# A change to a kernel

A Trainium2 kernel in raw Bass. Each change is traced through the code before it is run; then its result is given, and at the end why.

## The inputs

From the reference program:

~~~python
D_MODEL = 1024
BATCH = 1
SEQ = 512
DEPTH = 1
CTX_LEN = 256
GRID_W = 64
N_MIXERS = 2
EPS = 1e-6
N_MOD = 6
HG_EXPAND = 128
HG_HEADS = D_MODEL // HG_EXPAND
HG_DV = D_MODEL // HG_HEADS
HG_CHUNK = 64
N_HG_PROJ = 5
POOL_WINDOWS = (2, 4, 8, 16)
POOL_GROUPS = len(POOL_WINDOWS)
POOL_GDIM = D_MODEL // POOL_GROUPS
N_EXPERTS = 16
N_EXPERT_GROUPS = 4
EXPERTS_PER_GROUP = N_EXPERTS // N_EXPERT_GROUPS
TOP_K = 2
D_EXPERT = 256
DEPTH_2 = 2
CHUNK = 64
N_CONV_LAYERS = (DEPTH_2 + 1) // 2
N_GDN_LAYERS = DEPTH_2 // 2
CONV_WIDTH = 3
GDN_HEADS = 8
GDN_HEAD_DIM = D_MODEL // GDN_HEADS
GDN_QK_DIM = GDN_HEADS * GDN_HEAD_DIM
GDN_V_DIM = GDN_HEADS * GDN_HEAD_DIM
GDN_CONV_WIDTH = 4
GDN_IN_DIM = 2 * GDN_QK_DIM + 2 * GDN_V_DIM + 2 * GDN_HEADS
N_GROUPS = 8
EXPERTS_PER_GROUP_2 = 8
N_EXPERTS_2 = N_GROUPS * EXPERTS_PER_GROUP_2
D_EXPERT_2 = D_MODEL // 4
D_SHARED = D_MODEL // 2
MOE_BLOCK = 128
NORM_EPS = 1e-6
_drawn_inputs = setup_inputs
def setup_inputs(seed=0):
    out = dict(first_inputs(seed))
    for name, value in second_inputs(seed + 1).items():
        if name != "x":
            out[name + "_2"] = value
    return out
def setup_inputs(seed=0):
    import zlib
    import numpy as np
    out = dict(_drawn_inputs(seed))
    spreads = {}
    factors = {'ctx': 27.267,
     'c_ctx': 6.793,
     'hg_lb_bwd': 2.975,
     'gdn_norm_w_2': 14.11,
     'moe_group_b_2': 5.052,
     'moe_expert_b_2': 5.57,
     'hg_lb_fwd': 4.157}
    for name, (base, spread) in spreads.items():
        noise = np.random.default_rng([zlib.crc32(name.encode()), seed]).standard_normal(out[name].shape)
        drawn = base * np.exp(spread * noise) if base else spread * noise
        out[name] = __import__('jax').numpy.asarray(drawn.astype(out[name].dtype))
    for name, factor in factors.items():
        out[name] = (out[name] * factor).astype(out[name].dtype)
    return out
~~~

## The kernel

This version passes the check below. Parts that the changes do not touch are left out, as marked.

~~~python
F = 1024
NTOK = 512
NCTX = 256
EPS = 1e-6
def program(nc, I, out, dump=None, trace=None):
    import concourse.bass as bass
    from concourse import mybir
    from contextlib import ExitStack
    f32 = mybir.dt.float32
    i32 = mybir.dt.int32
    ACT = mybir.ActivationFunctionType
    ALU = mybir.AluOpType
    AX = mybir.AxisListType.X
    PH = ['start']
    ctx = ExitStack()
    ctx.__enter__()
    def sb(name, shape, dt=f32):
        return ctx.enter_context(nc.sbuf_tensor(name, shape, dt))
    def sem(name):
        return ctx.enter_context(nc.semaphore(name))
    class Queue:
        def __init__(self, name, chained):
            self.sem, self.n, self.ops, self.chained, self.first = sem(name), 0, [], chained, []
            self.outer = []
        def put(self, fn, waits=(), mark=True):
            waits = list(waits) + self.first
            self.first = []
# ... lines 28 to 34 stand in the diff
                self.n += 1
                self.ops[-1][2] = (self.sem, 1)
            return (self.sem, self.n)
        def begin(self):
            self.last()
            self.outer.append((self.ops, self.n))
            self.ops = []
        def end(self, over):
            self.last()
            outer, before = self.outer.pop()
            made = [(self.sem, before, self.n - before)] if self.n > before else []
            def dmas(ops):
# ... lines 47 to 54 stand in the diff
    PEQ, VEQ, ACQ, GPQ = Queue("s_pe", False), Queue("s_ve", True), Queue("s_ac", True), Queue("s_gp", True)
    SPQ = Queue("s_sp", False)
    QS = (SPQ, PEQ, VEQ, GPQ, ACQ)
    class Dma:
        def __init__(self, name, queue, n, once=False):
            self.q, self.sems, self.n, self.once = queue, [sem(f"{name}{i}") for i in range(n)], 0, once
        def put(self, fn, waits=()):
            s = self.sems[self.n % len(self.sems)]
            turn = self.n // len(self.sems)
            self.n += 1
            waits = list(waits) + ([(s, 16 * turn)] if turn else [])
            if self.q.chained and self.q.n:
# ... lines 67 to 73 stand in the diff
            return [(s, 16 * ((self.n - i + k - 1) // k)) for i, s in enumerate(self.sems) if self.n > i]
    RINGN = 8
    RD = Dma("d_ring", SPQ, RINGN)
    LD = Dma("d_ld", SPQ, 12)
    AD = Dma("d_act", ACQ, 8)
    GD = Dma("d_gp", GPQ, 8)
    def V(fn, *w):
        return VEQ.put(fn, w)
    def A(fn, *w):
        return ACQ.put(fn, w)
    def G(fn, *w):
        return GPQ.put(fn, w)
    def mm(o, l, r, st, sp, *w):
        PEQ.put(lambda e: e.matmul(o, l, r, start=st, stop=sp), w, mark=None)
    def tr(o, i, *w):
        PEQ.put(lambda e: e.transpose(o, i, ident[:, :]), w, mark=None)
    def act(o, i, f, *w, **kw):
        return A(lambda e: e.activation(o, i, f, **kw), *w)
    def tables():
        ACQ.put(lambda e: e.preload_act_table_set("natural_log_exp_and_others"), mark=False)
    def tt(Q, o, a, b, op, *w):
        return Q(lambda e: e.tensor_tensor(o, a, b, op), *w)
    def ts(Q, o, a, s1, s2, op0, op1, *w):
        if s2 is None:
            return Q(lambda e: e.tensor_scalar(o, a, s1, None, op0), *w)
        return Q(lambda e: e.tensor_scalar(o, a, s1, s2, op0, op1), *w)
    def stt(o, a, s, b, op0, op1, *w):
        return V(lambda e: e.scalar_tensor_tensor(o, a, s, b, op0, op1), *w)
    def red(o, a, op, *w):
        return V(lambda e: e.tensor_reduce(o, a, AX, op), *w)
    def cp(Q, o, a, *w):
        return Q(lambda e: e.tensor_copy(o, a), *w)
    def barrier():
        marks = [q.last() for q in (PEQ, VEQ, ACQ, GPQ)] + LD.marks() + AD.marks() + GD.marks()
        for q in (PEQ, VEQ, ACQ, GPQ):
            q.first = q.first + [m for m in marks if m[1]]
        return marks
    ring = sb("ring", [128, RINGN * 2048])
    ar = sb("arena", [128, 32256])
    ident, ones, triS, b64 = (sb(n, [128, 128]) for n in ("ident", "ones", "triS", "b64"))
    mf = sb("mf", [128, 128])
    mfi, mbi = sb("mfi", [128, 128], i32), sb("mbi", [128, 128], i32)
    mbc, mbsc, idc = (sb(n, [128, 64]) for n in ("mbc", "mbsc", "idc"))
    levc = [sb(f"lev{n}", [128, 64]) for n in (8, 16, 32, 64)]
    smask = sb("smask", [128, 768])
    iota = sb("iota", [128, 128])
# ... lines 120 to 125 stand in the diff
    mod2 = sb("mod2", [128, 96])
    nrm = sb("nrm", [128, 64])
    small = sb("small", [128, 256])
    lbc = sb("lbc", [128, 80])
    vec = sb("vec", [128, 432])
    PS = ctx.enter_context(nc.psum_tensor("PS", [128, 8, 512], f32))
    def view(off, *shape):
        n = 1
        for s in shape:
            n *= s
        v = ar[:, off:off + n]
        if len(shape) == 1:
            return v
        names = "abcd"[:len(shape)]
        return v.rearrange(f"p ({' '.join(names)}) -> p {' '.join(names)}", **dict(zip(names, shape)))
    def bc(a, *shape):
        return a.to_broadcast([a.shape[0], *shape])
    class Bank:
        def __init__(self, i):
            self.i, self.ap, self.free = i, PS[:, i, :], (VEQ.sem, 0)
# ... lines 146 to 149 left out
        def get(self):
            self.n += 1
            return self.which[(self.n - 1) % len(self.which)]
    allb = Banks(banks)
    EXTRA = {8: 14336, 9: 29768}
    class Unit:
        done = None
    class Ring:
        def __init__(self, slots, held):
            self.slots, self.n, self.held = slots, 0, held
        def load(self, src, k, reg=None):
# ... lines 161 to 166 left out
            waits = [lambda: before.done] if before else []
            dst = u.ap
            u.ready = RD.put(lambda e: e.dma_start(dst, src(e) if callable(src) else src), waits)
            return u
        def cols(self, w, c0):
            return self.load(w[:, c0:c0 + 256].rearrange("(k p) n -> p k n", p=128), 8)
    R = Ring(list(range(RINGN)), {})
    RA = Ring([6, 7], R.held)
    def fill(o, v):
        return G(lambda e: e.memset(o, v))
    def sel(o, i, pattern, base, cm, op=ALU.is_ge, fillv=0.0):
        return G(lambda e: e.affine_select(out=o, in_=i, pattern=pattern, compare_op=op, fill=fillv,
                                           base=base, channel_multiplier=cm))
    fill(ident[:, :], 0.0)
# ... lines 181 to 187 stand in the diff
        sel(v, ones[:, :].rearrange("p (j b) -> p j b", b=b), [[-b, 128 // b], [0, b]], 0, 1)
        return sel(v, v, [[b, 128 // b], [0, b]], b - 1, -1)
    mb, mbs, *lev = (view(256 + 128 * i, 128) for i in range(6))
    blockmask(b64, 64)
    sel(mf[:, :], b64[:, :], [[1, 128]], 0, -1)
    sel(mb[:, :], b64[:, :], [[-1, 128]], 0, 1)
    sel(mbs[:, :], b64[:, :], [[-1, 128]], -1, 1)
    G(lambda e: e.tensor_copy(mfi[:, :], mf[:, :]))
    G(lambda e: e.tensor_copy(mbi[:, :], mb[:, :]))
    for m, b in zip(lev, (8, 16, 32, 64)):
        blockmask(m, b)
    for i in (3, 2, 1):
        tt(G, lev[i][:, :], lev[i][:, :], lev[i - 1][:, :], ALU.subtract)
    for o, m in zip((mbc, mbsc, idc, *levc), (mb, mbs, ident, *lev)):
        for half in (slice(0, 64), slice(64, 128)):
# ... lines 203 to 212 left out
    consts = GPQ.last()
    crep = [view(15104 + 256 * i, 8, 32) for i in range(2)]
    stage = view(16384, 4, 128)
    z0 = V(lambda e: e.memset(stage, 0.0))
    rows = lambda v: v.rearrange("(r p) -> r p", p=128)
    loads = []
    def stage_in(j, r, src):
        loads.append(LD.put(lambda e: e.dma_start(stage[r:r + src.shape[0], j, :], src), [z0]))
    BM, N1, N2, LF, LB, CC = 0, 48, 56, 64, 80, 96
    stage_in(0, BM, rows(I["b_mod"][0]))
    stage_in(0, N1, rows(I["norm1_g"][0]))
    stage_in(0, N2, rows(I["norm2_g"][0]))
    stage_in(0, LF, I["hg_lb_fwd"].rearrange("a (r p) -> (a r) p", p=128))
    stage_in(0, LB, I["hg_lb_bwd"].rearrange("a (r p) -> (a r) p", p=128))
    stage_in(0, CC, rows(I["c"][0]))
    stage_in(0, CC + 8, rows(I["c_ctx"]))
    stage_in(0, CC + 16, rows(I["c_2"][0]))
    stage_in(1, 0, I["ada_b_2"].rearrange("a (r p) -> (a r) p", p=128))
    stage_in(1, 96, I["conv_w_2"][0].rearrange("a (r p) -> (a r) p", p=128))
    stage_in(2, 0, I["gdn_conv_w_2"][0].rearrange("a (r p) -> (a r) p", p=128))
    stage_in(3, 0, I["norm_w_2"].rearrange("a b (r p) -> (a b r) p", p=128))
# ... lines 234 to 240 stand in the diff
    tables()
    zc = [V(lambda e, o=o: e.memset(o, 0.0)) for o in crep][-1]
    cp(V, crep[0][:, :, 0:2], sc[:, 0:16].rearrange("p (v k) -> p k v", k=8), silu_c, zc)
    crep_done = cp(V, crep[1][:, :, 0], sc[:, 16:24])
    ROWV = {}
    at = 0
    vl = []
    for name, src in (("gnorm", I["hg_gnorm"][0]), ("gdn_norm", I["gdn_norm_w_2"][0]), ("rb", I["router_b"]),
                      ("gb0", I["moe_group_b_2"][0]), ("eb0", I["moe_expert_b_2"][0]),
                      ("gb1", I["moe_group_b_2"][1]), ("eb1", I["moe_expert_b_2"][1]),
                      ("alog", I["gdn_a_log_2"][0]), ("dt", I["gdn_dt_bias_2"][0])):
        n = src.shape[0]
        ROWV[name] = vec[:, at:at + n]
        vl.append(LD.put(lambda e, o=ROWV[name], s=src: e.dma_start(o, s.partition_broadcast(128))))
        at += n
    V(lambda e: e.memset(small[:, 128:129], 0.0), *vl, b0.free)
    PH[0] = 'mod1'
# ... lines 258 to 260 left out
    mread = [(PEQ.sem, 0)] * 2
    def mod_unit(w, u, which, nv, bias, dest, turn, ring_):
        un = ring_.cols(w, 256 * u)
        b = turn.get()
        for r_ in range(2):
            for j in range(4):
                mm(b.ap[32 * j:32 * j + 32, 0:256], crep[which][:, 4 * r_ + j, :], un.ap[:, 4 * r_ + j, :],
                   r_ == 0, r_ == 1, un.ready, crep_done, b.free)
        un.done = PEQ.last()
        i = mcount[0] % 2
        mcount[0] += 1
        b.free = j = act(mrows[i], b.ap[:, 0:256], ACT.Copy, un.done, mread[i])
        mod_flush()
        mpend.append(lambda: mod_turn(i, j, u, nv, bias, dest, turn))
    def mod_flush():
        while mpend:
            mlast[0] = mpend.pop()()
        return mlast[0]
    def mod_turn(i, j, u, nv, bias, dest, turn):
        b = turn.get()
        for f in range(2):
            tr(b.ap[:, f * 128:(f + 1) * 128], mrows[i][:, f * 128:(f + 1) * 128], j, b.free)
        mread[i] = pk = PEQ.last()
        t3 = mtmp[:, 0:2 * nv].rearrange("p (f v) -> p f v", v=nv)
        b.free = red(t3, b.ap[:, 0:256].rearrange("p (f j v) -> p f v j", j=4, v=32)[:, :, 0:nv, :], ALU.add, pk)
        return tt(V, dest[:, 2 * u:2 * u + 2, :], t3, bc(bias[:, 2 * u:2 * u + 2].unsqueeze(2), 2, nv), ALU.add)
    m1 = mod1[:, :].rearrange("p (f v) -> p f v", v=2)
    m2 = [mod2[:, 48 * i:48 * i + 48] for i in range(2)]
    PH[0] = 'norm1'
    xl = view(20480, 4, F)
# ... lines 291 to 305 stand in the diff
        return rsqrt(dst[:, 0:len(tiles)], n, ACQ.last())
    def rsqrt(s, n, *w):
        act(s, s, ACT.Ln, *w, scale=1.0 / n, bias=epsc[:, 0:1])
        return act(s, s, ACT.Exp, scale=-0.5)
    rs = small[:, 64:80]
    r = rstd_of(rs, [xc[:, t, :] for t in range(2)] + [xl[:, t, :] for t in range(4)], F, view(19456, F), jc, jl)
# ... lines 312 to 317 stand in the diff
        for t in range(2):
            tr(b.ap[:, t * 128:(t + 1) * 128], xc[:, t, k * 128:(k + 1) * 128], xn_done, b.free)
        for t in range(4):
            tr(b2.ap[:, t * 128:(t + 1) * 128], xl[:, t, k * 128:(k + 1) * 128], b2.free)
        pk = PEQ.last()
        b.free = ts(V, hT[:, k, 0:256], b.ap[:, 0:256], ABS1[:, k:k + 1], ABS1[:, 8 + k:9 + k], ALU.mult, ALU.add, pk)
        b2.free = act(hT[:, k, 256:768], b2.ap, ACT.Identity, pk, ab1, scale=ABS1[:, 16 + k:17 + k], bias=ABS1[:, 24 + k:25 + k])
    nd, la, lbm, lt = (lbc[:, 16 * i:16 * i + 16] for i in range(4))
    for d, c0 in enumerate((LF, LB)):
        tt(V, nd[:, 8 * d:8 * d + 8], colA[:, c0 + 8:c0 + 16], colA[:, c0:c0 + 8], ALU.subtract)
    j = VEQ.last()
    act(lt, nd, ACT.Abs, j)
    act(lt, lt, ACT.Exp, scale=-1.0)
    j = act(lt, lt, ACT.Ln, bias=ones[:, 0:1])
    ts(V, la, nd, 0.0, None, ALU.max, None)
    tt(V, la, la, lt, ALU.add, j)
    tt(V, lbm, la, nd, ALU.subtract)
    ts(V, la, la, -1.0, None, ALU.mult, None)
    ts(V, lbm, lbm, -1.0, None, ALU.mult, None)
    barrier()
    PH[0] = 'vg'
    w_in = I["hg_w_in"][0]
    v = view(6144, 6, F)
    sg = view(12288, 4, F)
    og = view(16384, 4, F)
    for u in range(4):
        un = R.cols(w_in, F + 256 * u)
# ... lines 345 to 352 left out
        un.done = pk
# ... lines 354 to 358 left out
        zd.append(GD.put(lambda e, o=o[ne * c_:, :], p=p: e.dma_start(
            o.rearrange("(t p) d -> p t d", p=p), bc(zrow[0:p].unsqueeze(1), o.shape[0] // p, F)), [zr]))
    P0 = 20480
    qt_, kt_, kd, qcz = [], [], [], []
    for o in (P0, 12288):
        qt_.append(view(o, 512))
        kt_.append(view(o + 512, 512))
        kd.append(view(o + 1024, 768))
        qcz.append(view(o + 1792, 8, 128))
    kdz = view(P0 + 2816, 12, 128)
    scT = [view(P0 + 4352, 4, 128), view(P0 + 4864, 4, 128)]
    Sall = view(P0 + 5376, 8, 128)
    Stm = view(P0 + 6400, 2, 128)
    qT = view(P0 + 6656, 512)
    T = [view(P0 + 7168 + 768 * i, 768) for i in range(6)]
    assert P0 + 7168 + 768 * 6 <= 32256
# ... lines 375 to 380 stand in the diff
    def step(g):
        next(g, None)
    def proj(it):
        h, d = it // 2, it % 2
        if it % 4 == 0:
            hgu["q"] = R.cols(w_in, 128 * h)
            hgu[0] = R.cols(w_in, 2 * F + 128 * h)
            hgu[1] = R.cols(w_in, 3 * F + 128 * h)
        off = 128 * (h % 2)
        un = hgu[d]
        for k in range(8):
            mm(banks[1].ap, un.ap[:, k, off:off + 128], hT[:, k, 256:768], k == 0, k == 7, un.ready, banks[1].free)
        yield
        for k in range(8):
            mm(banks[2].ap[:, 0:256], un.ap[:, k, off:off + 128], hT[:, k, 0:256], k == 0, k == 7, banks[2].free)
        un.done = PEQ.last()
# ... lines 397 to 451 left out
    def body(it):
        h, d = it // 2, it % 2
        i = it % 2
        hc = slice(128 * h, 128 * h + 128)
# ... lines 456 to 461 left out
        pk = PEQ.last()
# ... lines 463 to 471 left out
        ba.free = k1 = cp(V, kz[64:128, 0:4, 1, :], a4[64:128])
        act(kz[0:64, 4:6, 0, :], b4[0:64], ACT.Copy, pk)
        bb.free = k2 = act(kz[64:128, 4:6, 1, :], b4[64:128], ACT.Copy)
        m, o, src = (mfi, mbi)[d], scT[d], bs.ap.rearrange("p (t c) -> p t c", c=128)
        bs.free = sco = V(lambda e, o=o, m=m, src=src: e.copy_predicated(o, bc(m[:, :].unsqueeze(1), 4, 128), src), ps_)
# ... lines 477 to 479 left out
        for s0 in (0, 4, 8):
# ... lines 481 to 485 left out
            for x_, n in enumerate(part):
                s_ = s0 + x_
                kv = b.ap[:, x_ * 128:(x_ + 1) * 128]
                if s_ < 3:
                    dst = Stm[:, s_ % 2, :]
                else:
                    dst = Sall[:, s_ - 3 if d == 0 else 10 - s_, :]
                if s_ == 0:
                    st = cp(V, dst, kv, pk, pe)
                else:
                    st = stt(dst, prev, dec[i][:, n:n + 1], kv, ALU.mult, ALU.add, pk, M_["dec", it], pe)
                prev = dst
            b.free = st
        M_["st", it] = st
        yield
        b = pb.get()
        for p in range(4):
            o = b.ap[:, p * 128:(p + 1) * 128]
            mm(o, scT[d][:, p, :], v[:, 2 + p, hc], True, False, sco, b.free)
            for n in (2 * p, 2 * p + 1):
                mm(o, qcz[i][:, n, :], Sall[:, n, :], False, n % 2 == 1, st, *made)
        M_["pe", it] = pk = PEQ.last()
        yield
        b3 = b.ap.rearrange("p (t c) -> p t c", c=128)
# ... lines 510 to 516 stand in the diff
        for _ in range(n):
            i, u = ada.pop(0)
            if i < 0:
                mod_unit(I["w_mod"][0], u, 0, 2, colA[:, BM:BM + 48], m1, pb, RA)
            else:
                mod_unit(I["ada_w_2"][i], u, 1, 1, colB[:, 48 * i:48 * i + 48], m2[i].unsqueeze(2), pb, RA)
    PH[0] = 'hgrn'
    R.slots, R.n = [0, 1, 2, 3, 4, 5], 0
    for it in (0, 1):
        for _ in proj(it):
            pass
        if it == 0:
            for _ in elem(0):
                pass
    for it in range(16):
        B = body(it)
# ... lines 533 to 535 left out
        step(B)
        step(B)
        step(P)
        ada_units(2)
        step(E)
        step(B)
        step(P)
        ada_units(2)
        step(E)
        step(B)
# ... lines 546 to 587 stand in the diff
            b = turn.get()
            for t in range(4):
                tr(b.ap[:, t * 128:(t + 1) * 128], src[:, t, k * 128:(k + 1) * 128], b.free, *w)
            pk = PEQ.last()
            o = dst[:, k, :]
            if ab is None:
                b.free = act(o, b.ap, ACT.Copy, pk) if k % 2 else cp(V, o, b.ap, pk)
            elif k % 2:
                b.free = act(o, b.ap, ACT.Identity, pk, jab, scale=ab[:, k:k + 1], bias=ab[:, 8 + k:9 + k])
            else:
                b.free = ts(V, o, b.ap, ab[:, k:k + 1], ab[:, 8 + k:9 + k], ALU.mult, ALU.add, pk)
            last.append(b.free)
            if then and k:
                then(k - 1, last[-2])
        if then:
            then(7, last[-1])
        return last[-2:]
    def row_of(col, dst, diag, *w):
        d3 = diag.rearrange("p (k j) -> p k j", j=128)
        j = tt(G, d3, bc(ident[:, :].unsqueeze(1), 8, 128), bc(col.unsqueeze(2), 8, 128), ALU.mult, ACQ.last(), VEQ.last(), *w)
        for n in range(2):
            b = allb.get()
            mm(b.ap, ones[:, :], diag[:, n * 512:(n + 1) * 512], True, True, j, b.free)
            pk = PEQ.last()
            b.free = act(dst[:, n * 512:(n + 1) * 512], b.ap, ACT.Copy, pk)
        return b.free
    def out_proj(aT, w, kt, evac, *waits):
        for u in range(4):
            un = R.cols(w, 256 * u) if kt == 8 else None
            for p in range(2):
                b = allb.get()
                for t in (2 * p, 2 * p + 1):
                    for k in range(8):
                        mm(b.ap[:, (t % 2) * 256:(t % 2) * 256 + 256], aT[:, k, t * 128:(t + 1) * 128], un.ap[:, k, :],
                           k == 0, k == 7, un.ready, b.free, *waits)
# ... lines 623 to 631 stand in the diff
        o = tmpo[:, cnt[0] % 2]
        cnt[0] += 1
        fr = tt(V, o, b, bc(grow[:, 256 * u:256 * u + 256].unsqueeze(1), 2, 256), ALU.mult, pk, gr)
# ... lines 635 to 641 stand in the diff
    xn_d = nc.dram_tensor("xn_d", (NTOK, F), f32, kind="Internal").ap()
    XN, H2T = view(4096, 4, F), view(8192, 8, 512)
    RT0 = 12288
    XG = [view(16384 + 1024 * i, F) for i in range(3)]
    XGT = [view(19456 + 1024 * i, 8, 128) for i in range(2)]
    SG = [view(21504 + 256 * i, 256) for i in range(2)]
    AA = [view(22016 + 256 * i, 256) for i in range(2)]
    AT = [view(22528 + 256 * i, 2, 128) for i in range(2)]
    YB = [view(23040 + 1024 * i, F) for i in range(2)]
    GROW, DIAG = view(25088, F), view(26112, F)
    SHA = view(27136, 4, 512)
# ... lines 653 to 659 stand in the diff
        NB, y_d = NS + NV, y_ds[NE]
        NY = (NE + NOV) * C
        th = thr[:, 16:16 + NTH] if G_ == 1 else thr[:, 0:NTH]
        PH[0] = f'moe{layer}r'
        NR = 16 if layer < 0 else 73
        rt = [RT0]
        def tmp(*shape, dt=None):
            n = 1
            for s in shape:
                n *= s
            o = view(rt[0], *shape)
# ... lines 671 to 684 stand in the diff
        def logits(k, j):
# ... lines 686 to 692 stand in the diff
            PEQ.put(lambda e, o=o, i_=i_: e.transpose(o, i_, ident[0:NR, 0:NR]), [b.free, j], mark=None)
        pk = PEQ.last()
        gr = row_of(gate_col, GROW, RTX[:, 0:1024], pk)
        if layer < 0:
            gr = row_of(colD[:, 64:72], view(27136, F), RTX[:, 1024:2048])
        L = tmp(4, NR)
        b3 = b.ap[:, 0:4 * NR].rearrange("p (t n) -> p t n", n=NR)
        BIG = 1024.0
        def first_max(a, n, g, oh, mx, cand, mn=None):
            red(mx, a, ALU.max)
            tt(V, cand, a, bc(mx.unsqueeze(2), g, n), ALU.is_ge)
            stt(cand, cand, -BIG, bc(iota[:, 0:n].unsqueeze(1), g, n), ALU.mult, ALU.add)
            mn = RTY[:, 0:g] if mn is None else mn
            red(mn, cand, ALU.min)
# ... lines 707 to 770 left out
        pk = PEQ.last()
# ... lines 772 to 786 left out
        b.free = VEQ.last()
# ... lines 788 to 817 left out
        pk = PEQ.last()
# ... lines 819 to 821 left out
        b.free = VEQ.last()
# ... lines 823 to 862 left out
        PH[0] = f'moe{layer}b'
        free = dict(xg=[zx] * 3, xgt=[zx] * 2, at=[zx] * 2, yb=[None] * 2, sg=[zx] * 2, aa=[zx] * 2)
# ... lines 865 to 872 left out
        def turn(n):
# ... lines 874 to 883 left out
            for k in range(4, 8):
                bb.free = act(XGT[i][:, k, :], bb.ap[:, (k - 4) * 128:(k - 3) * 128], ACT.Identity, pk, free["xgt"][i],
                              scale=ab[:, k:k + 1], bias=ab[:, 8 + k:9 + k])
# ... lines 887 to 905 left out
        def loads(n, ws):
# ... lines 907 to 965 left out
        S = shared_steps() if shared is not None else iter(())
        next(S, None)
        for n in range(NS):
# ... lines 969 to 973 left out
            if n + 1 < NS:
                turn(n + 1)
            if n:
                loads(n - 1, (2,))
                down(n - 1)
# ... lines 979 to 984 stand in the diff
        loads(NS - 1, (2,))
        down(NS - 1)
        PH[0] = f'moe{layer}o'
        barrier()
        def fetch(e):
            count[e] = e.value_load(nvi[0:1, 0:1], min_val=0, max_val=NOV)
        for q in QS:
            q.put(fetch, [ei_done], mark=False)
# ... lines 993 to 1008 left out
        done = barrier()
        PH[0] = f'moe{layer}c'
# ... lines 1011 to 1014 left out
        def mix(t):
# ... lines 1016 to 1020 left out
            if layer < 0:
                tt(V, XN[:, t, :], XN[:, t, :], GROW, ALU.mult, gr)
                j = tt(V, x[:, t, :], x[:, t, :], XN[:, t, :], ALU.add)
                return square(t, x[:, t, :], 0, j)
            return square(t, XN[:, t, :], 0, j)
        def final(t, r):
            return stt(x[:, t, :], x[:, t, :], rs[:, t:t + 1], view(27136, F), ALU.mult, ALU.mult, r, gr)
        return tiles(mix, final if layer < 0 else post(GROW, gr), after)
    def square(t, src, c, *w):
        ss = rs[:, c + t:c + t + 1]
        act(DIAG, src, ACT.Square, *w, accum_out=ss)
        return rsqrt(ss, F)
    def post(grow, gr, *w):
        def f(t, r):
            stt(XN[:, t, :], XN[:, t, :], rs[:, t:t + 1], grow, ALU.mult, ALU.mult, r, gr)
# ... lines 1036 to 1042 stand in the diff
            if i < 4:
                m[i] = first(i)
            if 0 <= i - 1 < 4:
                j = second(i - 1, m[i - 1])
                if after:
                    m[i - 1] = after(i - 1, j)
            if after and 0 <= i - 2 < 4:
                j = norm_x(i - 2, m[i - 2])
        return j
    def again(t, j):
        return square(t, x[:, t, :], 4, j)
    def x_tile(t):
# ... lines 1055 to 1061 stand in the diff
    abn = [[nrm[:, 32 * i + 16 * s:32 * i + 16 * s + 16] for s in range(2)] for i in range(2)]
    gts = [[small[:, 192 + 16 * i + 8 * s:200 + 16 * i + 8 * s] for s in range(2)] for i in range(2)]
    for i in range(2):
        for s in range(2):
            ab(abn[i][s], colD[:, 32 * i + 16 * s:32 * i + 16 * s + 8], m2[i], 3 * s)
            tt(V, gts[i][s], m2[i][:, 24 * s + 16:24 * s + 24], colD[:, 32 * i + 16 * s + 8:32 * i + 16 * s + 16], ALU.mult)
    PH[0] = 'conv'
    h0 = transposed(XN, H2T, xn, ab=abn[0][0])
# ... lines 1070 to 1072 left out
    wc = I["conv_in_w_2"][0]
    cw = lambda i, f: colB[:, 96 + 8 * i + f:97 + 8 * i + f]
    for p in range(4):
        us = [R.cols(wc, F * s + 256 * p) for s in (1, 2, 0)]
        for f in range(2):
# ... lines 1078 to 1086 left out
            bs[0].free = j = act(cg, bs[0].ap, ACT.Copy, ms[0], VEQ.last())
            bs[1].free = tt(V, u, cg, bs[1].ap, ALU.mult, ms[1], j)
            ts(V, y, u, cw(2, ft), None, ALU.mult, None)
            stt(y[:, 1:512], u[:, 0:511], cw(1, ft), y[:, 1:512], ALU.mult, ALU.add)
            stt(y[:, 2:512], u[:, 0:510], cw(0, ft), y[:, 2:512], ALU.mult, ALU.add)
            bs[2].free = tt(V, y, y, bs[2].ap, ALU.mult, ms[2])
    gr = row_of(gts[0][0], GROW, DIAG)
    def keep_rows(u, p, b, pk):
        o = XN[:, 2 * p:2 * p + 2, 256 * u:256 * u + 256]
        return act(o, b, ACT.Copy, pk) if p else cp(V, o, b, pk)
    out_proj(YT, I["conv_out_w_2"][0], 8, keep_rows, VEQ.last())
    xn = tiles(lambda t: square(t, XN[:, t, :], 0, VEQ.last()), post(GROW, gr), again)
    if dump:
# ... lines 1100 to 1106 stand in the diff
    PH[0] = 'gdn0'
    x_d = nc.dram_tensor("x_d", (NTOK, F), f32, kind="Internal").ap()
    xs = AD.put(lambda e: e.dma_start(x_d.rearrange("(t p) d -> p t d", p=128), x), [VEQ.last()])
    hG = H2T
    hg_done = transposed(XN, hG, xn, ab=abn[1][0])
    barrier()
    wi = I["gdn_in_w_2"][0]
    z = view(0, 4, F)
    WBA = view(28672, 8, 16)
    jb = LD.put(lambda e: e.dma_start(WBA, wi[:, 4096:4112].rearrange("(k p) n -> p k n", p=128)), barrier())
    Uu = view(4096, 4, F)
    nwT = view(12288, 8, 512)
    qdT = view(16384, 8, 512)
    kde = view(20480, 4, F)
    atT = view(24576, 8, 256)
# ... lines 1122 to 1131 left out
        un = R.cols(wi, 3 * F + 256 * u)
# ... lines 1133 to 1140 left out
        un.done = pk
# ... lines 1142 to 1149 left out
    pk = PEQ.last()
    ba = tl(4, 16)
    b.free = cp(V, ba, b.ap[:, 0:64].rearrange("p (t n) -> p t n", n=16), pk)
# ... lines 1153 to 1158 left out
    act(g1, g1, ACT.Exp, scale=-1.0)
# ... lines 1160 to 1170 left out
    pk = PEQ.last()
    cp(V, gc.rearrange("p t h -> p (t h)"), b.ap[:, 0:32], pk)
    b.free = j = tt(V, gk.rearrange("p t h -> p (t h)"), b.ap[:, 32:64], gc.rearrange("p t h -> p (t h)"), ALU.subtract)
# ... lines 1174 to 1176 left out
    decs = tl(8, 8)
    bar = barrier()
    R.slots, R.n = [0, 1, 2, 3], 0
# ... lines 1180 to 1204 left out
    b3 = lambda b: b.ap.rearrange("p (t c) -> p t c", c=128)
# ... lines 1206 to 1209 left out
    PH[0] = 'head'
    def pre(h):
# ... lines 1212 to 1226 left out
        for s, dst in enumerate(Ts[h % 2]):
# ... lines 1228 to 1238 left out
        for _ in range(4):
# ... lines 1240 to 1243 left out
    def norm(h):
# ... lines 1245 to 1255 left out
        b.free = act(qdT[:, h, :], b.ap, ACT.Exp, j)
# ... lines 1257 to 1259 left out
        for n, (sc_, eb) in enumerate(((128.0, 1), (1.0, 0))):
            dst = Ts[h % 2][n]
# ... lines 1262 to 1283 left out
        pk = PEQ.last()
        b.free = cp(V, dst, c3(b), pk)
        return b.free
    def sol(h):
        hc = slice(128 * h, 128 * h + 128)
# ... lines 1289 to 1306 left out
        bk2.free = jn = tt(V, NN, c3(bk2), DS, ALU.mult, ps_)
        bq.free = j = tt(V, XQ, c3(bq), DX, ALU.mult)
# ... lines 1309 to 1313 left out
        pk = PEQ.last()
# ... lines 1315 to 1318 left out
        b, b2 = sbk.get(), sbk.get()
        p1 = quads(b, PT, DC, jd, jdt)
        b.free = j2 = cp(V, P2, c3(b), p1)
        p2 = quads(b2, DC, PT)
        yield
        b2.free = j2t = cp(V, NT, c3(b2), p2)
# ... lines 1325 to 1329 left out
        bvr.free = tt(V, bv, b3(bvr), bc(beta[:, :, h:h + 1], 4, 128), ALU.mult, pk, end)
        yield
        j4 = cp(V, P4, c3(bP4), j4)
        bP4.free = tt(V, XX, XX, P4, ALU.add)
# ... lines 1334 to 1337 left out
        b.free = jx = tt(V, XX, XX, c3(b), ALU.add, p1)
        bkr.free = rv = tt(V, kde[:, :, hc], b3(bkr), bc(gk[:, :, h:h + 1], 4, 128), ALU.mult)
# ... lines 1340 to 1342 left out
        b.free = jm = tt(V, XX, XX, c3(b), ALU.subtract, p1)
# ... lines 1344 to 1356 left out
        b, b0, b1 = (sbk.get() for _ in range(3))
# ... lines 1358 to 1360 left out
        pk = PEQ.last()
        b.free = act(Uu[:, :, hc], b3(b), ACT.Copy, pk)
# ... lines 1363 to 1369 left out
        yield
    for g in (pre(0), norm(0), pre(1)):
        for _ in g:
            pass
    for h in range(8):
        N = norm(h + 1) if h < 7 else iter(())
        P = pre(h + 2) if h < 6 else iter(())
        for _ in sol(h):
            next(N, None)
            next(P, None)
        for g in (N, P):
            for _ in g:
                pass
# ... lines 1383 to 1418 stand in the diff
    if dump:
# ... lines 1420 to 1434 stand in the diff
    for s in (4, 5, 6, 7):
# ... lines 1436 to 1442 stand in the diff
    xn = tiles(lambda t: square(t, XN[:, t, :], 0, VEQ.last()), post(GROW, gr, x2), again)
    if dump:
        dump("x5", x)
    moe2(1, xn, None)
    fin = AD.put(lambda e: e.dma_start(out[0].rearrange("(t p) d -> p t d", p=128), x), [VEQ.last()])
    block = ctx.enter_context(nc.Block())
    ends = AD.marks()
    def emit(q, tailw=()):
        def waits_of(eng, waits, seen):
            need = {}
            for w in waits:
# ... lines 1454 to 1460 left out
        def run(eng, ops, seen):
            for op in ops:
                if op[0] is None:
                    _, over, inner, made = op
                    if not inner:
                        continue
                    with eng.If(over(eng)):
                        run(eng, inner, dict(seen))
                    with eng.Else():
                        for s, before, n in made:
                            if before:
# ... lines 1472 to 1478 stand in the diff
                    trace(i, ph)
                if inc:
                    i.then_inc(*inc)
        def go(eng):
            run(eng, q.ops, {})
# ... lines 1484 to 1488 left out
    block.vector(emit(VEQ))
    block.gpsimd(emit(GPQ))
    block.scalar(emit(ACQ, ends))
# ... lines 1492 to 1513 left out
~~~

## The check

Each version is built for the chip and then run in the instruction-level simulator with its race detector on. The run must end, and the outputs must be finite and agree with the reference within bounds. A version can fail by a data race, a semaphore race, a deadlock, NaN or inf, wrong values, a read of memory that it has not written, or a refusal by the build. The simulator fills memory that was never written with NaN and refuses most reads of bytes that still belong to an earlier tile.

## Change 1, to the kernel above

~~~diff
--- before.py
+++ after.py
@@ -28,7 +28,7 @@
             if self.chained and self.n:
                 waits.append((self.sem, self.n))
             self.n += bool(mark)
-            self.ops.append([fn, waits, (self.sem, 1) if mark else mark, PH[0]])
+            self.ops.append([fn, waits, (self.sem, 1) if mark else mark, None, PH[0]])
             return (self.sem, self.n)
         def last(self):
             if self.ops and self.ops[-1][0] is not None and self.ops[-1][2] is None:
@@ -47,8 +47,8 @@
                 for i in ops:
                     if i[0] is None:
                         yield from dmas(i[2])
-                    elif i[2] and i[2][1] == 16 and i[4] is not None:
-                        yield (i[2][0], i[4], 16)
+                    elif i[2] and i[3] is not None:
+                        yield (i[2][0], i[3], 16)
             made += dmas(self.ops)
             outer.append([None, over, self.ops, made])
             self.ops = outer
@@ -67,7 +67,7 @@
                 waits.append((self.q.sem, self.q.n))
             waits += self.q.first
             self.q.first = []
-            self.q.ops.append([fn, waits, (s, 16), PH[0], None if self.once else 16 * turn])
+            self.q.ops.append([fn, waits, (s, 16), None if self.once else 16 * turn, PH[0]])
             return (s, 16 * (turn + 1))
         def marks(self):
             k = len(self.sems)
@@ -120,6 +120,7 @@
     thr = sb("thr", [128, 24])
     epsc = sb("epsc", [128, 2])
     tok1 = sb("tok1", [128, 4])
+    wrt = sb("wrt", [128, 584])
     cols = sb("cols", [128, 512])
     sc = sb("sc", [128, 24])
     mod1 = sb("mod1", [128, 96])
@@ -181,7 +182,7 @@
     fill(ones[:, :], 1.0)
     fill(epsc[:, 0:1], EPS)
     fill(epsc[:, 1:2], 128 * EPS)
-    sel(ident[:, :], ident[:, :], [[-1, 128]], 0, 1, ALU.not_equal, 1.0)
+    jid = sel(ident[:, :], ident[:, :], [[-1, 128]], 0, 1, ALU.not_equal, 1.0)
     sel(triS[:, :], ones[:, :], [[1, 128]], -1, -1)
     def blockmask(o, b):
         v = o[:, :].rearrange("p (j b) -> p j b", b=b)
@@ -234,7 +235,7 @@
     stage_in(3, 64, rows(I["final_g"]))
     b0 = allb.get()
     for j in range(4):
-        tr(b0.ap[:, j * 128:(j + 1) * 128], stage[:, j, :], consts, *loads)
+        tr(b0.ap[:, j * 128:(j + 1) * 128], stage[:, j, :], jid, *loads)
     b0.free = act(cols[:, :], b0.ap, ACT.Copy, PEQ.last())
     colA, colB, colC, colD = (cols[:, j * 128:(j + 1) * 128] for j in range(4))
     silu_c = act(sc[:, :], colA[:, CC:CC + 24], ACT.Silu)
@@ -291,15 +292,6 @@
     xc = view(24576, 2, F)
     jc = LD.put(lambda e: e.dma_start(xc, I["ctx"][0].rearrange("(t p) d -> p t d", p=128)))
     jl = LD.put(lambda e: e.dma_start(xl, I["x"][0].rearrange("(t p) d -> p t d", p=128)))
-    for u in range(8):
-        mod_unit(I["w_mod"][0], u, 0, 2, colA[:, BM:BM + 48], m1, allb, R)
-    mod_flush()
-    ABS1 = small[:, 0:48]
-    def ab(dst, g, mod, ch):
-        stt(dst[:, 0:8], mod[:, 8 * ch + 8:8 * ch + 16], 1.0, g, ALU.add, ALU.mult)
-        return cp(V, dst[:, 8:16], mod[:, 8 * ch:8 * ch + 8])
-    ab(ABS1[:, 0:16], colA[:, N1:N1 + 8], m1[:, :, 1], 0)
-    ab1 = ab(ABS1[:, 16:32], colA[:, N1:N1 + 8], m1[:, :, 0], 0)
     def rstd_of(dst, tiles, n, scratch, *w):
         for i, t in enumerate(tiles):
             act(scratch, t, ACT.Square, *w, accum_out=dst[:, i:i + 1])
@@ -312,6 +304,15 @@
     for t in range(6):
         xt = xc[:, t, :] if t < 2 else xl[:, t - 2, :]
         xn_done = ts(V, xt, xt, rs[:, t:t + 1], None, ALU.mult, None, r)
+    for u in range(8):
+        mod_unit(I["w_mod"][0], u, 0, 2, colA[:, BM:BM + 48], m1, allb, R)
+    mod_flush()
+    ABS1 = small[:, 0:48]
+    def ab(dst, g, mod, ch):
+        stt(dst[:, 0:8], mod[:, 8 * ch + 8:8 * ch + 16], 1.0, g, ALU.add, ALU.mult)
+        return cp(V, dst[:, 8:16], mod[:, 8 * ch:8 * ch + 8])
+    ab(ABS1[:, 0:16], colA[:, N1:N1 + 8], m1[:, :, 1], 0)
+    ab1 = ab(ABS1[:, 16:32], colA[:, N1:N1 + 8], m1[:, :, 0], 0)
     hT = view(0, 8, 768)
     for k in range(8):
         b, b2 = allb.get(), allb.get()
@@ -375,6 +376,7 @@
     zz = [G(lambda e, o=o: e.memset(o, 0.0)) for o in (qcz[0], qcz[1], kdz, scT[0], scT[1])][-1]
     dec = [small[:, 80:92], small[:, 160:172]]
     ch = lambda a: a.rearrange("p (n c) -> p n c", c=64)
+    hs = small[:, 96:128].rearrange("p (t h) -> p t h", h=8)
     pb = Banks(banks[3:8])
     hgu = {}
     M_ = {}
@@ -510,7 +512,9 @@
         if d == 0:
             M_["o"] = b.free = act(og[:, :, hc], b3, ACT.Copy, pk, *zd)
         else:
-            M_["o"] = b.free = tt(V, og[:, :, hc], og[:, :, hc], b3, ALU.add, pk, M_["o"])
+            j = tt(V, og[:, :, hc], og[:, :, hc], b3, ALU.add, pk, M_["o"])
+            for t in range(4):
+                M_["o"] = b.free = act(b3[:, t, :], og[:, t, hc], ACT.Square, j, accum_out=hs[:, t, h:h + 1])
         yield
     ada = [(-1, u) for u in range(8, 24)] + [(i, u) for i in range(2) for u in range(24)]
     def ada_units(n):
@@ -546,42 +550,13 @@
         step(P)
         step(E)
         step(B)
-    mods = mod_flush()
-    for u in range(4):
-        un = R.cols(w_in, 4 * F + 256 * u)
-        for p in range(2):
-            b = allb.get()
-            for t in (2 * p, 2 * p + 1):
-                for k in range(8):
-                    mm(b.ap[:, (t % 2) * 256:(t % 2) * 256 + 256], hT[:, k, 256 + t * 128:256 + (t + 1) * 128],
-                       un.ap[:, k, :], k == 0, k == 7, un.ready, b.free)
-            pk = PEQ.last()
-            o = sg[:, 2 * p:2 * p + 2, 256 * u:256 * u + 256]
-            b.free = act(o, b.ap.rearrange("p (t n) -> p t n", t=2), ACT.Silu, pk, M_["pe", 15], mods)
-        un.done = pk
-    for t in range(4):
-        o = sg[:, t, :].rearrange("p (h d) -> p h d", d=128)
-        tt(G, o, o, bc(ROWV["gnorm"].unsqueeze(1), 8, 128), ALU.mult, ACQ.last())
-    tables()
+    mod_flush()
     ab(ABS1[:, 32:48], colA[:, N2:N2 + 8], m1[:, :, 0], 3)
     barrier()
     if dump:
         dump("o", og)
     R.slots, R.n = list(range(RINGN)), 0
     PH[0] = 'hgout'
-    hs = small[:, 96:128].rearrange("p (t h) -> p t h", h=8)
-    oT = view(6144, 8, 512)
-    x = view(0, 4, F)
-    jx = LD.put(lambda e: e.dma_start(x, I["x"][0].rearrange("(t p) d -> p t d", p=128)), barrier())
-    for t in range(4):
-        sq = view(20480 + 1024 * t, F)
-        j = act(sq, og[:, t, :], ACT.Square)
-        red(hs[:, t, :], sq.rearrange("p (h d) -> p h d", d=128), ALU.add, j)
-    j = rsqrt(small[:, 96:128], 128, VEQ.last())
-    for t in range(4):
-        o3 = og[:, t, :].rearrange("p (h d) -> p h d", d=128)
-        tt(V, o3, o3, bc(hs[:, t, :].unsqueeze(2), 8, 128), ALU.mult, j)
-        tt(V, og[:, t, :], og[:, t, :], sg[:, t, :], ALU.mult)
     def transposed(src, dst, *w, ab=None, turn=allb, then=None):
         last, jab = [], VEQ.last()
         for k in range(8):
@@ -623,9 +598,44 @@
                 pk = PEQ.last()
                 b.free = evac(u, p, b.ap.rearrange("p (t n) -> p t n", t=2), pk)
             un.done = pk
-    mo = transposed(og, oT, VEQ.last())
+    oT = view(6144, 8, 512)
+    x = view(0, 4, F)
     grow = view(25600, F)
     gr = row_of(m1[:, 16:24, 0], grow, view(26624, F))
+    j = rsqrt(small[:, 96:128], 128)
+    for t in range(4):
+        o3 = og[:, t, :].rearrange("p (h d) -> p h d", d=128)
+        tt(V, o3, o3, bc(hs[:, t, :].unsqueeze(2), 8, 128), ALU.mult, j)
+        tt(V, o3, o3, bc(ROWV["gnorm"].unsqueeze(1), 8, 128), ALU.mult)
+    mo, jg = [], []
+    def turn_gated(u):
+        for k in (2 * u, 2 * u + 1):
+            b = allb.get()
+            for t in range(4):
+                tr(b.ap[:, t * 128:(t + 1) * 128], og[:, t, k * 128:(k + 1) * 128], b.free, *jg[u])
+            pk = PEQ.last()
+            b.free = act(oT[:, k, :], b.ap, ACT.Copy, pk) if k % 2 else cp(V, oT[:, k, :], b.ap, pk)
+            mo.append(b.free)
+    for u in range(4):
+        un = R.cols(w_in, 4 * F + 256 * u)
+        js = []
+        for p in range(2):
+            b = allb.get()
+            for t in (2 * p, 2 * p + 1):
+                for k in range(8):
+                    mm(b.ap[:, (t % 2) * 256:(t % 2) * 256 + 256], hT[:, k, 256 + t * 128:256 + (t + 1) * 128],
+                       un.ap[:, k, :], k == 0, k == 7, un.ready, b.free)
+            pk = PEQ.last()
+            c = slice(256 * u, 256 * u + 256)
+            b.free = act(sg[:, 2 * p:2 * p + 2, c], b.ap.rearrange("p (t n) -> p t n", t=2), ACT.Silu, pk)
+            js.append(tt(V, og[:, 2 * p:2 * p + 2, c], og[:, 2 * p:2 * p + 2, c], sg[:, 2 * p:2 * p + 2, c], ALU.mult, b.free))
+        jg.append(js)
+        un.done = pk
+        if u:
+            turn_gated(u - 1)
+    jx = LD.put(lambda e: e.dma_start(x, I["x"][0].rearrange("(t p) d -> p t d", p=128)), [PEQ.last()])
+    turn_gated(3)
+    tables()
     tmpo = view(27648, 2, 2, 256)
     cnt = [0]
     def add_gated(u, p, b, pk):
@@ -635,7 +645,7 @@
         xs = x[:, 2 * p:2 * p + 2, 256 * u:256 * u + 256]
         tt(V, xs, xs, o, ALU.add, jx)
         return fr
-    out_proj(oT, I["hg_w_out"][0], 8, add_gated, *mo)
+    out_proj(oT, I["hg_w_out"][0], 8, add_gated, *mo[-2:])
     barrier()
     if dump:
         dump("x1", x)
@@ -653,7 +663,17 @@
     WR = view(29184, 8, 73)
     RTX = view(29768, 2048)
     RTY = view(31816, 64)
-    def moe(layer, NE, ab, wg, wu, wd, shared, gate_col, xn, after):
+    def router_weights(layer, *w):
+        NR = 16 if layer < 0 else 73
+        o = wrt[:, 0:8 * NR].rearrange("p (k n) -> p k n", n=NR)
+        if layer < 0:
+            parts = ((o, I["router_w"]),)
+        else:
+            parts = ((o[:, :, 0:8], I["moe_group_w_2"][layer]), (o[:, :, 8:72], I["moe_expert_w_2"][layer]),
+                     (o[:, :, 72:73], I["shared_gate_w_2"][layer]))
+        return o, [LD.put(lambda e, o=o, s=s: e.dma_start(o, s.rearrange("(k p) n -> p k n", p=128),
+                                                          allow_slow_non_contiguous=True), w) for o, s in parts]
+    def moe(layer, NE, ab, wg, wu, wd, shared, gate_col, xn, after, router):
         G_ = 1 if layer < 0 else 2
         W, C, NTH, NOV = ((128, 128, 3, 7), (64, 40, 12, 26))[G_ - 1]
         NS, NV = NE // G_, NOV // G_
@@ -671,14 +691,8 @@
             rt[0] += n
             assert rt[0] <= 14336
             return o if dt is None else o.bitcast(dt)
-        wr = view(29184, 8 * NR).rearrange("p (k n) -> p k n", n=NR)
-        pre = barrier()
-        if layer < 0:
-            jw = [LD.put(lambda e: e.dma_start(wr, I["router_w"].rearrange("(k p) n -> p k n", p=128)), pre)]
-        else:
-            jw = [LD.put(lambda e, o=o, s=s: e.dma_start(o, s.rearrange("(k p) n -> p k n", p=128), allow_slow_non_contiguous=True), pre)
-                  for o, s in ((wr[:, :, 0:8], I["moe_group_w_2"][layer]), (wr[:, :, 8:72], I["moe_expert_w_2"][layer]),
-                               (wr[:, :, 72:73], I["shared_gate_w_2"][layer]))]
+        wr, jw = router
+        barrier()
         zx = [G(lambda e, o=o: e.memset(o, 0.0)) for o in XG][-1]
         xd = AD.put(lambda e: e.dma_start(xn_d.rearrange("(t p) d -> p t d", p=128), XN), [xn])
         bL = banks[7]
@@ -686,7 +700,8 @@
             mm(bL.ap[0:NR, :], wr[:, k, :], H2T[:, k, :], k == 0, k == 7, bL.free, j, *jw)
         transposed(XN, H2T, xn, ab=ab, turn=Banks(banks[0:6]), then=logits)
         LT = DIAG[0:NR, 0:512]
-        bL.free = j = act(LT, bL.ap[0:NR, :], ACT.Copy, PEQ.last())
+        pk_router = PEQ.last()
+        bL.free = j = act(LT, bL.ap[0:NR, :], ACT.Copy, pk_router)
         b = banks[6]
         for t in range(4):
             o, i_ = b.ap[:, t * NR:(t + 1) * NR], LT[:, t * 128:(t + 1) * 128]
@@ -979,6 +994,8 @@
             if 0 < n < NS - 1:
                 loads(n + 1, (0, 1))
             next(S, None)
+            if n == 4 and layer < 1:
+                ahead.append(router_weights(layer + 1, pk_router))
         hidden(NS - 1)
         for _ in S:
             pass
@@ -1036,7 +1053,7 @@
             return tt(V, x[:, t, :], x[:, t, :], XN[:, t, :], ALU.add, *w)
         return f
     def norm_x(t, r):
-        return ts(V, XN[:, t, :], x[:, t, :], rs[:, 4 + t:5 + t], None, ALU.mult, None, r)
+        return act(XN[:, t, :], x[:, t, :], ACT.Copy, r, scale=rs[:, 4 + t:5 + t])
     def tiles(first, second, after):
         m, j = {}, None
         for i in range(4 + 2):
@@ -1055,7 +1072,8 @@
         return square(t, x[:, t, :], 4, VEQ.last())
     for t in range(4):
         xn = norm_x(t, x_tile(t))
-    xn = moe(-1, 16, ABS1[:, 32:48], I["moe_w_gate"][0], I["moe_w_up"][0], I["moe_w_down"][0], None, m1[:, 40:48, 0], xn, again)
+    ahead = [router_weights(-1)]
+    xn = moe(-1, 16, ABS1[:, 32:48], I["moe_w_gate"][0], I["moe_w_up"][0], I["moe_w_down"][0], None, m1[:, 40:48, 0], xn, again, ahead[-1])
     if dump:
         dump("x2", x)
     PH[0] = 'b2'
@@ -1100,7 +1118,7 @@
         dump("x3", x)
     def moe2(i, xn, after):
         return moe(i, 64, abn[i][1], I["moe_w_gate_2"][i], I["moe_w_up_2"][i], I["moe_w_down_2"][i],
-            (I["shared_w_gate_2"][i], I["shared_w_up_2"][i], I["shared_w_down_2"][i]), gts[i][1], xn, after)
+            (I["shared_w_gate_2"][i], I["shared_w_up_2"][i], I["shared_w_down_2"][i]), gts[i][1], xn, after, ahead[-1])
     xn = moe2(0, xn, again)
     if dump:
         dump("x4", x)
@@ -1383,36 +1401,55 @@
     barrier()
     PH[0] = 'rec'
     oR = view(8192, 4, F)
-    S_, Sd, vn = (ring[:, 8192 + 1024 * i:9216 + 1024 * i] for i in range(3))
+    Sp = [ring[:, 8192 + 1024 * i:9216 + 1024 * i] for i in range(2)]
+    Sd, vn, sq = (ring[:, 10240 + 1024 * i:11264 + 1024 * i] for i in range(3))
     s3 = lambda a: a.rearrange("p (h d) -> p h d", d=128)
-    fill(S_, 0.0)
-    jv = fill(vn, 0.0)
-    js = jv
-    two = [PS[:, 2 * i:2 * i + 2, :].rearrange("p a n -> p (a n)") for i in range(4)]
-    fr = [[] for _ in range(4)]
+    js = [fill(Sp[0], 0.0)] * 2
+    hh_ = [slice(0, 512), slice(512, 1024)]
+    hd = lambda h: slice(128 * h, 128 * h + 128)
+    fr = {}
+    po = {}
+    jz = None
+    def read_out(p, Q, Q2):
+        j = act(sq, oR[:, p, :], ACT.Square, VEQ.last())
+        red(hs[:, p, :], s3(sq), ALU.add, j)
+        j = rsqrt(hs[:, p, :], 128, VEQ.last())
+        tt(Q, s3(oR[:, p, :]), s3(oR[:, p, :]), bc(hs[:, p, :].unsqueeze(2), 8, 128), ALU.mult, j)
+        return tt(Q2, oR[:, p, :], oR[:, p, :], z[:, p, :], ALU.mult)
     for n in range(8):
         p, off = n // 2, 64 * (n % 2)
         half = slice(off, off + 64)
         cs = slice(64 * n, 64 * n + 64)
-        A_, B_, C_ = (0, 2, 1) if n % 2 == 0 else (3, 2, 1)
-        hs_ = [slice(128 * h, 128 * h + 128) for h in range(8)]
-        for h in range(8):
-            mm(two[A_][half, hs_[h]], nwT[:, h, cs], S_[:, hs_[h]], True, True, js, jv, *fr[A_])
-        pk = PEQ.last()
-        jsd = tt(G, s3(Sd), s3(S_), bc(decs[:, :, n:n + 1], 8, 128), ALU.mult, js)
-        jn = tt(V, vn[half, :], two[A_][half, :], Uu[half, p, :], ALU.add, pk)
-        fr[A_] = [jn]
-        for h in range(8):
-            mm(two[B_][:, hs_[h]], kde[half, p, hs_[h]], vn[half, hs_[h]], True, True, jn, *fr[B_])
-        pkv = PEQ.last()
-        for h in range(8):
-            mm(two[C_][half, hs_[h]], qdT[:, h, cs], S_[:, hs_[h]], True, False, *fr[C_])
-            mm(two[C_][half, hs_[h]], atT[half, h, p * 64:(p + 1) * 64], vn[half, hs_[h]], False, True)
-        po = PEQ.last()
-        fr[C_] = [act(oR[half, p, :], two[C_][half, :], ACT.Copy, po)]
-        js = tt(V, S_, Sd, two[B_], ALU.add, pkv, po, jsd)
-        fr[B_] = [js]
-        jv = po
+        Sn, Sx = Sp[n % 2], Sp[(n + 1) % 2]
+        A_ = [PS[:, (0, 6)[n % 2] + f, :] for f in range(2)]
+        B_ = [PS[:, 4 + f, :] for f in range(2)]
+        C_ = [PS[:, 2 + f, :] for f in range(2)]
+        pa, jn, pb_ = [0, 0], [0, 0], [0, 0]
+        loc = lambda h: slice(128 * (h % 4), 128 * (h % 4) + 128)
+        for f in range(2):
+            for h in range(4 * f, 4 * f + 4):
+                mm(A_[f][half, loc(h)], nwT[:, h, cs], Sn[:, hd(h)], True, True, js[f], *fr.get(("A", n % 2, f), []))
+            pa[f] = PEQ.last()
+        jsd = [tt(G, s3(Sd[:, hh_[f]]), s3(Sn[:, hh_[f]]), bc(decs[:, 4 * f:4 * f + 4, n:n + 1], 4, 128), ALU.mult, js[f])
+               for f in range(2)]
+        for f in range(2):
+            jn[f] = tt(V, vn[half, hh_[f]], A_[f][half, :], Uu[half, p, hh_[f]], ALU.add, pa[f], *po.get((n - 2, f), []))
+            fr["A", n % 2, f] = [jn[f]]
+            for h in range(4 * f, 4 * f + 4):
+                mm(B_[f][:, loc(h)], kde[half, p, hd(h)], vn[half, hd(h)], True, True, jn[f], *fr.get(("B", f), []))
+            pb_[f] = PEQ.last()
+        for f in range(2):
+            js[f] = tt(V, Sx[:, hh_[f]], Sd[:, hh_[f]], B_[f], ALU.add, pb_[f], jsd[f], *po.get((n - 1, f), []))
+            fr["B", f] = [js[f]]
+            for h in range(4 * f, 4 * f + 4):
+                mm(C_[f][half, loc(h)], qdT[:, h, cs], Sn[:, hd(h)], True, False, *fr.get(("C", f), []))
+                mm(C_[f][half, loc(h)], atT[half, h, p * 64:(p + 1) * 64], vn[half, hd(h)], False, True)
+            k_ = PEQ.last()
+            po[n, f] = [k_]
+            fr["C", f] = [act(oR[half, p, hh_[f]], C_[f][half, :], ACT.Copy, k_)]
+        if n % 2 and n < 7:
+            jz = read_out(p, G, G)
+    jz2 = read_out(3, V, V)
     for b in banks:
         b.free = VEQ.last()
     barrier()
@@ -1420,15 +1457,6 @@
         dump("og", oR)
     PH[0] = 'gdnout'
     OT = view(12288, 8, 512)
-    for t in range(4):
-        sq = view(20480 + 1024 * t, F)
-        j = act(sq, oR[:, t, :], ACT.Square)
-        red(hs[:, t, :], sq.rearrange("p (h d) -> p h d", d=128), ALU.add, j)
-    j = rsqrt(small[:, 96:128], 128, VEQ.last())
-    for t in range(4):
-        o3 = oR[:, t, :].rearrange("p (h d) -> p h d", d=128)
-        tt(V, o3, o3, bc(hs[:, t, :].unsqueeze(2), 8, 128), ALU.mult, j)
-        jz = tt(V, oR[:, t, :], oR[:, t, :], z[:, t, :], ALU.mult)
     end = barrier()
     x2 = LD.put(lambda e: e.dma_start(x, x_d.rearrange("(t p) d -> p t d", p=128)), end)
     R.slots, R.n = [4, 5, 6, 7, 0, 1, 2, 3], 0
@@ -1436,7 +1464,7 @@
         u = Unit()
         u.done = end
         R.held[s] = u
-    mo = transposed(oR, OT, jz)
+    mo = transposed(oR, OT, jz, jz2)
     j = barrier()
     gr = row_of(gts[1][0], GROW, DIAG)
     out_proj(OT, I["gdn_out_w_2"][0], 8, keep_rows, *mo)
@@ -1472,7 +1500,7 @@
                                 eng.wait_ge(s, before)
                             eng.sem_inc(s, n)
                     continue
-                fn, waits, inc, ph = op[:4]
+                fn, waits, inc, _, ph = op
                 waits_of(eng, waits, seen)
                 i = fn(eng)
                 if trace and i is not None:
~~~

### Trace

1. Hunks in order.
   - Queue records gain a fifth field. `dmas` reads `i[3]`, and the emitter unpacks five fields.
   - `wrt`, [128, 584] f32, is added.
   - `jid` names the identity select, and the first transposes wait on `jid` instead of `consts`.
   - Mod units 0 to 7 and `ABS1` move below the norm of `xc`/`xl`.
   - `hs` moves up. Squares of `og` are accumulated inside `body` (ACT writes a pool bank and `hs`).
   - The gate projection moves into `hgout`, with `turn_gated` and a later `x` load.
   - Router weights go to `wrt`, prefetched at `n == 4`.
   - `norm_x` moves from V to ACT.
   - The recurrence is split by halves with two states `Sp`; `read_out` goes inside its loop, and the `fill` of `vn` goes.

2. Records. A compute op is `[fn, waits, inc, None, PH]`, a DMA op `[fn, waits, (s,16), base, PH]`, and an If record keeps four fields with `op[0] is None` handled first. `i[2] and i[3] is not None` skips compute ops and `once` DMAs. `last` still edits index 2. The unpack `fn, waits, inc, _, ph = op` matches both five-field forms.

3. Space. Ring 65536 + arena 129024 = 194560. Four 128-wide masks 2048, `mf` 512, `mfi`/`mbi` 1024, three 64-wide 768, `levc` 1024, `smask` 3072, `iota` 512, `thr` 96, `epsc` 8, `tok1` 16, `cols` 2048, `sc` 96, `mod1` 384, `mod2` 384, `nrm` 256, `small` 1024, `lbc` 320, `vec` 1728 bring it to 209880. Adding `wrt` 2336 gives 212216. The Trainium skill's SBUF page gives about 208 KiB usable, about 212,800 bytes, so about 600 bytes remain. Rounding `epsc` and `tok1` to 32 bytes costs 40. It fits narrowly, unless an unprinted line allocates more.

4. What went away with `consts`? `tr(b0.ap..., stage[:, j, :], consts, *loads)` made PE, then ACT through `b0.free = act(cols...)`, then V through `silu_c`, follow every Pool constant op. Now PE follows only the identity select.
   - `ident`, `ones` and both `epsc` columns are filled before `jid` on the chained Pool queue, so the transposes, `bias=epsc` and `bias=ones[:, 0:1]` remain ordered.
   - After `jid`, Pool builds `mb, mbs, *lev = (view(256 + 128 * i, 128) for i in range(6))`, arena columns 256 to 1023. It writes `mb`, `mbs` and `lev`, reads `mb` for `mbi`, and subtracts among the `lev` tiles.
   - The loop copying them to `mbc`, `levc` and the rest has its body left out.

5. Who next writes columns 256 to 1023? `hT = view(0, 8, 768)`. At k=0, ACT writes `hT[:, 0, 256:768]`, columns 256 to 767. At k=1, V writes columns 768 to 1023. Later k lie above 1536. Is any Pool wait in front of these?
   - ACT write at k=0: waits `pk` and `ab1`. `pk` follows transposes that wait on `xn_done` and bank frees.
   - `xn_done`: V, waiting on `r`, an ACT op from `rstd_of` with `jc`, `jl` (LD DMAs issued with no waits).
   - `ab1`: V after `mod_flush`. The mod units wait on `un.ready`, `crep_done`, `b.free`, `mread`. `crep_done` is V behind `silu_c` and `zc`; `silu_c` is ACT behind PE behind `jid`.
   - V's `small` memset waits on `vl` and `b0.free`, none from Pool.

   The first printed `barrier()` collecting `GPQ.last()` comes after the `lbc` arithmetic, later than both writes. The lines at 203 to 212 and 258 to 260 are unprinted and could in principle hold a V or ACT op waiting on Pool. None is visible, and `consts = GPQ.last()` had its only printed use in the line changed. So Pool's accesses to columns 256 to 1023 and the `hT` writes are on separate engines with no chain between them. The overview page calls the engines independent unless a semaphore stands between them. Eight mod-unit loads make Pool likely to finish first in time, but likely timing is not an order.

6. Do the moved mod units disturb `xc`/`xl`? `crep` is 15104 to 15615, the norm scratch is 19456 to 20479, `xl` starts at 20480. The extents of `mrows` and `mtmp` are unprinted. They stay in use during `hgrn`, beside `og` from 16384 and the P0 block, which cover the scratch range, so an overlap there is implausible.

7. Body square. `j` is V's add; four ACT squares write `b3[:, t, :]` f32 in the pool bank V has just read, and `b.free` becomes the last of them. The next head touches other `og` columns. `hs` is `small[:, 96:128]`, clear of `dec` at 80:92 and 160:172 and of `rs` at 64:80. All 32 columns are written over h=0..7 before `rsqrt`.

8. `hgout`. A barrier precedes it, so `sg` over `qt_[1]` and `oT` over `v` are safe. `x` (0 to 4095) overlaps `hT`; `jx` waits on `PEQ.last()` after u=3's matmuls. `turn_gated(0)` runs after u=1 with `jg[0]`, `turn_gated(3)` last. `mo[-2:]` holds k=6 on V and k=7 on ACT, both chained queues, which cover earlier k.

9. Router. The first load into `wrt` has no earlier reader. Prefetches at n=4 happen for layers -1 and 0 and wait on `pk_router`, after the logits matmuls. Each logits matmul waits `*jw`. Unprinted moe lines might name the removed `pre`; that cannot be settled here. In `norm_x`, the [128,1] scale is an ACT operand form the skill allows; `r` is on ACT and followed V's write of `x` through `square`.

10. Recurrence. Banks: A 0/1 even, 6/7 odd, B 4/5, C 2/3.
   - n=0: Sn=Sp[0] filled, Sx=Sp[1] written whole by both `js`.
   - n=1: `js` writes Sp[0] and waits `po[0, f]`, covering C's reads; Pool's read was covered by `jsd` at n=0.
   - n=2: `vn[0:64]` is rewritten after `po[0, f]`. Pool's rewrite of `Sd` waits `js[f]`.
   - n=7: odd A banks wait on n=5's `jn`, and `read_out(3, V, V)` follows the last ACT copy through the ACT chain.

   `vn` needs no fill: both matmuls read only `vn[half]`. `sq` (ring 12288 to 13311) is rewritten after `VEQ.last()`. Pool's operands in `read_out` are all SBUF.

11. Weighing. The records, reuse of `wrt`, gate pipeline and recurrence close on printed waits. The one open place is met early: Pool's mask temporaries at arena 256 to 1023 against the first `hT` writes, left unordered once `jid` replaced `consts`. The values would probably be right, but the race detector is expected to report the missing order. The remaining doubt is an unprinted wait, or a detector that looks only at accesses overlapping in time.

Verdict before the run: it fails with a data race (chance of passing: 24 in 100).

### Result

The version failed with a data race.

~~~text
RaceCondition: Single-core race (core 0)
WRITE(arena) without proper synchronization with prior op READ(arena) which is Pool instruction #47, but this WRITE is only synchronized with Pool instructions through #10.
Prior Instruction I-22584 :  PL TensorCopy wait:S[s_gp]>=41 out=[dt.float32@iota_set:[[128, 128], [1, 128]]] in=[dt.int32@arena_set:[[32256, 128], [1, 128]]]  update:S[s_gp]++1
Current Instruction I-16366 : DVE TensorScalarPtr wait:S[s_ve]>=32 out=[dt.float32@arena_set:[[32256, 128], [1, 256]]] in=[dt.float32@PS_set+512:[[4096, 128], [1, 256]], dt.float32@small_set:[[256, 128], [1, 1]], dt.float32@small_set+8:[[256, 128], [1, 1]]] op0=AluOpType.mult reverse0=False op1=AluOpType.add reverse1=False apply_transpose=False is_tensor_scalar_addr=False is_scalar_tensor_tensor=False is_tensor_tensor_scan=False negate_second_output=False  update:S[s_ve]++1
~~~

## Trying a fix

Steps 4 and 5 name the lost `consts` order. The DVE write is `hT[:, 0, 0:256]`, a range step 5 missed; Pool #47 likely reads an unprinted temporary in columns 0 to 127 for `iota`. The `hT` writes need `consts`; one wait before their shared `pk` orders V and ACT.

~~~diff
--- before.py
+++ after.py
@@ -318,5 +318,5 @@
         b, b2 = allb.get(), allb.get()
         for t in range(2):
-            tr(b.ap[:, t * 128:(t + 1) * 128], xc[:, t, k * 128:(k + 1) * 128], xn_done, b.free)
+            tr(b.ap[:, t * 128:(t + 1) * 128], xc[:, t, k * 128:(k + 1) * 128], xn_done, consts, b.free)
         for t in range(4):
             tr(b2.ap[:, t * 128:(t + 1) * 128], xl[:, t, k * 128:(k + 1) * 128], b2.free)
~~~

The first `xc` transpose now follows every constant op, and both `hT` writes wait on a later `pk`, so columns 0 to 1023 are handed over in order. The early transposes keep `jid`. Pool waits on nothing from PE here, so no cycle arises, and space is unchanged. The remaining risk is a later fault in the gate, router or recurrence hunks, which this run never reached; their printed waits look closed. Chance of passing: 80 in 100.

The patched version passed the check.

The run confirms that `consts` before the `k` = 0 transposes orders both `hT` writers; it was simulated, not run on a chip. This cures the fault and keeps `jid` on the early transposes. It orders slightly more than needed: those transposes read no Pool scratch, so their overlap with the mask work is given up. The message prints Pool #47 reading columns 0 to 127 into `iota`; only the kernel lines that stage those columns and copy them are left out. The other hunks were not tested alone.

## Why change 1 failed

The deciding rule is on the Trainium skill's overview page: engines run in parallel and synchronize only through semaphores. Before the change the broad wait held PE behind all Pool constant work, ACT through `b0.free` and V through `silu_c`. On a chip a late Pool could read `hT` data where it expects the source of `iota`. Nothing in the failing version orders the two.

The trace in hindsight. Steps 4 and 5 decided it: the dropped `consts` wait and the missing Pool wait before `hT`.

Step 5 is incomplete: "At k=1, V writes columns 768 to 1023" leaves out V's write of columns 0 to 255 at k=0, the reported one. Step 11 misplaces "The one open place" at "arena 256 to 1023": the reported read is of columns 0 to 127. The mask columns lacked an order for the same reason, and the same wait covers them.

Two smaller statements are wrong and decide nothing. Step 1 says that queue records gain a fifth field: DMA records already had five, and only their order changed. Step 5 says that the `jc` and `jl` DMAs are issued with no waits: `Dma.put` adds a wait for the earlier turn of the reused semaphore, which orders nothing behind Pool's later constant ops.

The doubt about an unprinted Pool wait is settled for the reported pair: the write was ordered behind Pool only through #10. The other doubt, a detector that looks only at accesses overlapping in time, gave no escape here: the missing order was reported. The SBUF sum, 212216 bytes, recounts correctly, and the build took the version.

Step 6 rested on the unprinted extents of `mrows` and `mtmp`, and step 9 left unprinted uses of `pre` open. The patched version passed with both unchanged, so neither made the check fail.

To carry over. When a broad wait such as `consts` is narrowed to one producer, list every region the other covered ops read or write. Find the first later writer of each, and the first later reader of what they wrote, on every engine and for every slice, and check that some other wait still orders it.
